# A change to a kernel

A Trainium2 kernel in raw Bass. Each change is traced through the code before it is run; then its result is given, and at the end why.

## The inputs

From the reference program:

~~~python
D_MODEL = 1024
BATCH = 1
SEQ = 512
DEPTH = 1
DEC_BATCH = 8
DEC_SEQ = 1
PAST_LEN = 512
PAGE_SIZE = 128
H_DIFF = 4
DH_DIFF = 64
H_DSA = 8
DH_DSA = 64
H_IDX = 8
DH_IDX = 64
TOPK_MAX = 256
N_GROUPS = 4
EXPERTS_PER_GROUP = 8
N_EXPERTS = N_GROUPS * EXPERTS_PER_GROUP
D_EXPERT = 512
TOP_K_EXPERTS = 2
ROPE_THETA = 10000.0
EPS = 1e-6
Q_BLOCK = 128
DSA_Q_BLOCK = 64
W_DIFF = H_DIFF * 2 * DH_DIFF
W_DSA = H_DSA * DH_DSA
W_IDX_Q = H_IDX * DH_IDX
SPLIT_SIZES = (W_DIFF, W_DIFF, W_DIFF, W_DSA, W_DSA, W_DSA, W_IDX_Q, DH_IDX, H_IDX, D_MODEL, D_MODEL)
P_TOTAL = 3 * W_DIFF + 3 * W_DSA + W_IDX_Q + DH_IDX + H_IDX + 2 * D_MODEL
kernel_name = 'diffattn_dsa_hiermoe_step'
~~~

The reference program's inputs, by name, type and shape:

~~~text
x_prompt: float32 [1, 512, 1024]
x_sample: float32 [8, 1, 1024]
cache_diff_k: float32 [1, 40, 128, 4, 2, 64]
cache_diff_v: float32 [1, 40, 128, 4, 128]
cache_dsa_k: float32 [1, 40, 128, 8, 64]
cache_dsa_v: float32 [1, 40, 128, 8, 64]
cache_idx_k: float32 [1, 40, 128, 64]
page_table: int32 [8, 4]
g_mix: float32 [1, 1024]
w_in: float32 [1, 1024, 5704]
g_q_diff: float32 [1, 64]
g_k_diff: float32 [1, 64]
lam_q1: float32 [1, 64]
lam_k1: float32 [1, 64]
lam_q2: float32 [1, 64]
lam_k2: float32 [1, 64]
g_subln: float32 [1, 128]
g_q_dsa: float32 [1, 64]
g_k_dsa: float32 [1, 64]
w_o_diff: float32 [1, 512, 1024]
w_o_dsa: float32 [1, 512, 1024]
w_out: float32 [1, 1024, 1024]
g_ffn: float32 [1, 1024]
w_group: float32 [1, 1024, 4]
w_router: float32 [1, 1024, 32]
w_gate: float32 [1, 32, 1024, 512]
w_up: float32 [1, 32, 1024, 512]
w_down: float32 [1, 32, 512, 1024]
~~~

## The kernel

This version passes the check below. Parts that the changes do not touch are left out, as marked.

~~~python
import concourse.bass as bass
from concourse import mybir
from contextlib import ExitStack
import numpy as np
F32, I32 = mybir.dt.float32, mybir.dt.int32
ALU = mybir.AluOpType
ACT = mybir.ActivationFunctionType
AX = mybir.AxisListType
D = 1024
KD = D // 128
SEQ, NS = 512, 8
NT = SEQ // 128
TILES = NT + 1
TOK = SEQ + NS
ROWS = [128] * NT + [NS]
H, DH = 8, 64
W = H * DH
NB = W // 128
PAGE, NPAGE = 128, 4
# ... lines 20 to 25 left out
NE = NG * EG
# ... lines 27 to 30 left out
EPS = 1e-6
LAM_INIT = 0.2
MASKED, TAKEN = -2.0e38, -3.0e38
C_ID, C_LT, C_ONE, C_CM = 0, 128, 256, 384
# ... lines 35 to 61 left out
        self.eng, self.sem, self.n = eng, sem, 0
# ... lines 63 to 78 left out
    return sum(is_turned(v) for v in UNITS[:u])
def normed_before(u):
    return sum(k in NORMED for k, _ in UNITS[:u])
def small_product(nc, bank, xT, w, steps):
    for j in range(steps):
        for g in range(NB):
            last = nc.tensor.matmul(bank[32 * g:32 * g + NS, 0:128], xT[:, j, 0:NS], w[:, j, 128 * g:128 * g + 128],
                                    start=j == 0, stop=j == steps - 1)
    return last
def normalise_inputs(nc, io, s):
    with ExitStack() as ctx:
# ... lines 90 to 94 left out
        sem = lambda n: ctx.enter_context(nc.semaphore("n_" + n))
        x_in, consts_in, x_sq, rms, x_scaled, turned, evicted, tables_in, chain = map(
# ... lines 97 to 159 left out
def project(nc, io, s):
    U = len(UNITS)
    with ExitStack() as ctx:
        sb = lambda n, sh, dt=F32: ctx.enter_context(nc.sbuf_tensor("p_" + n, sh, dt))
        ps = lambda n, sh: ctx.enter_context(nc.psum_tensor("p_" + n, sh, F32))
        sem = lambda n: ctx.enter_context(nc.semaphore("p_" + n))
# ... lines 166 to 184 left out
        xs = [ps(f"xs{n}", [128, W]) for n in range(2)]
# ... lines 186 to 204 left out
        def _(sp):
# ... lines 206 to 208 left out
            for b in range(NS):
                for n in range(NPAGE):
                    page = sp.value_load(ptab[0:1, b * NPAGE + n:b * NPAGE + n + 1], min_val=0, max_val=s.pool - 1)
                    sp.dma_start(pages_i[:, b, n, :], io["cache_idx_k"][0, page]).then_inc(pages_in, 16)
            for u, (k, i) in enumerate(UNITS):
                p = ROWS[i]
                if k in STORED:
                    sp.wait_ge(y_ready, u + 1)
                    dst = io["new_%s_%s" % (out_of[k], "p" if i < NT else "s")]
                    dst = dst[128 * i:128 * i + p] if i < NT else dst[:]
# ... lines 219 to 237 left out
        def _(pe):
            nt = ne = 0
            def turn(u):
                nonlocal nt
                if u < 0 or not is_turned(UNITS[u]):
                    return
                k, i = UNITS[u]
                p = ROWS[i]
                pe.wait_ge(y_ready, u + 1)
                if nt >= 2:
                    pe.wait_ge(turn_out, nt - 1)
                bank = tp[nt % 2]
                if k == "qi" and i == NT:
                    for h in range(H):
                        last = nc.tensor.transpose(bank[0:DH, NS * h:NS * h + NS], y[0:p, u % 4, DH * h:DH * h + DH], s.ident[0:p, 0:p])
                else:
                    for j in range(1 if k == "kw" else NB):
                        last = nc.tensor.transpose(bank[:, p * j:p * j + p], y[0:p, u % 4, 128 * j:128 * j + 128], s.ident[0:p, 0:p])
                last.then_inc(turned, 1)
                nt += 1
# ... lines 258 to 312 left out
        def _(act):
            ns = nt = nx = nz = 0
            for u in range(U + 2):
# ... lines 316 to 331 left out
                if v >= 0 and is_turned(UNITS[v]):
# ... lines 333 to 336 left out
                    if k == "kw":
                        ins = nc.scalar.copy(kiT[:, 128 * i:128 * i + 128] if i < NT else kiTs[:], bank[:, 0:p])
                    elif k == "qi" and i == NT:
                        act.wait_ge(blk0, 1)
                        ins = nc.scalar.copy(qblk[:].rearrange("d (b c) -> d b c", c=72)[:, :, 0:H],
                                             bank[0:DH, 0:NS * H].rearrange("d (h b) -> d b h", h=H))
                        ins.then_inc(blk0, 1)
                    else:
                        dst = (qiT if k == "qi" else s.T[k])[:, :, 128 * i:128 * i + p]
                        ins = nc.scalar.copy(dst, bank[:, 0:NB * p].rearrange("f (j t) -> f j t", j=NB))
# ... lines 347 to 390 left out
        def _(dve):
# ... lines 392 to 405 left out
            def finish(u):
# ... lines 407 to 423 left out
                if k == "kw":
                    n, hh = DH, 1
                    src = bank[0:p, 0:DH].unsqueeze(1)
                    cos, sin = s.rope[0:p, 0, i, :], s.rope[0:p, 1, i, :]
                elif k == "qi":
                    n, hh = W, H
                    src = heads(bank[0:p, :])
                    cos, sin = s.rope[0:p, 0, i, :], s.rope[0:p, 1, i, :]
                else:
# ... lines 433 to 439 left out
                    src = heads(t0[0:p, :])
                va = ta[0:p, 0:n].rearrange("p (h d) -> p h d", h=hh)
                vb = tb[0:p, 0:n].rearrange("p (h d) -> p h d", h=hh)
# ... lines 443 to 464 left out
            for u in range(U + 1):
# ... lines 466 to 469 left out
                for t, h in extras.get(u, ()):
# ... lines 471 to 475 left out
                    ins = nc.vector.scalar_tensor_tensor(acc[:], relu[:, nx % 2, 0:n], wi[:, t, h:h + 1],
# ... lines 477 to 506 left out
A_UNITS = [(t, kind, h) for t in range(NT) for kind in "ds" for h in range(H)]
JOBS = [(t, kind, h if kind == "s" else h // 2, n) for n, (t, kind, h) in enumerate(A_UNITS) if kind == "s" or h % 2]
JOB_OF = {n: next(q for q, j in enumerate(JOBS) if j[3] >= n) for n in range(len(A_UNITS))}
LAG = 3
def attend_prompt(nc, io, s):
    UN, JN = len(A_UNITS), len(JOBS)
    with ExitStack() as ctx:
        sb = lambda n, sh, dt=F32: ctx.enter_context(nc.sbuf_tensor("a_" + n, sh, dt))
        ps = lambda n, sh: ctx.enter_context(nc.psum_tensor("a_" + n, sh, F32))
        sem = lambda n: ctx.enter_context(nc.semaphore("a_" + n))
# ... lines 517 to 522 left out
        S = [ps(f"S{n}", [128, W]) for n in range(3)]
        T = [ps(f"T{n}", [128, W]) for n in range(2)]
        O = [ps(f"O{n}", [128, W]) for n in range(2)]
        OT = ps("OT", [128, W])
        (lams_in, lam_sum, lam_exp, chain, scored, max_ready, p_ready, combined, turned, copied, pv_done, o_sq, o_ms, o_rs,
         pool_chain, o_ready, o_turned, o_done) = map(sem, (
# ... lines 529 to 534 left out
        def _(sp):
            for n, l in enumerate(("lam_q1", "lam_q2", "lam_k1", "lam_k2")):
                sp.dma_start(lams[:, n, :], io[l].to_broadcast([128, DH])).then_inc(lams_in, 16)
            sp.dma_start(s.gsub[:], io["g_subln"].rearrange("a p -> p a"), allow_slow_non_contiguous=True).then_inc(lams_in, 16)
        @block.tensor
        def _(pe):
            def turn(q):
                t, kind, h, n = JOBS[q]
                if kind == "d":
                    pe.wait_ge(combined, pairs_before(n + 1))
                    src = mix[:, (pairs_before(n + 1) - 1) % 2, :]
                else:
                    pe.wait_ge(p_ready, n + 1)
                    src = prob[:, n % 4, :]
                if q >= 2:
                    pe.wait_ge(copied, q - 1)
                for b in range(t + 1):
                    last = nc.tensor.transpose(T[q % 2][:, 128 * b:128 * b + 128], src[:, 128 * b:128 * b + 128], s.ident[:])
                last.then_inc(turned, 1)
            def values(q):
                t, kind, h, n = JOBS[q]
                g = 2 * t + (kind == "s")
                pe.wait_ge(copied, q + 1)
                if h == 0 and g >= 2:
                    pe.wait_ge(o_ready, g - 1)
                w = W // (4 if kind == "d" else 8)
                for b in range(t + 1):
                    last = nc.tensor.matmul(O[g % 2][:, w * h:w * h + w], pT[:, q % 2, 128 * b:128 * b + 128],
                                            s.v[KQV[kind][2]][:, b, w * h:w * h + w], start=b == 0, stop=b == t)
                last.then_inc(pv_done, 1)
            def turn_output(g):
                pe.wait_ge(o_ready, g + 1)
# ... lines 567 to 573 left out
            for n in range(UN + LAG + 1):
                if n < UN:
                    t, kind, h = A_UNITS[n]
# ... lines 577 to 593 left out
        def _(act):
# ... lines 595 to 597 left out
            def copy(q):
                t = JOBS[q][0]
                act.wait_ge(turned, q + 1)
                if q >= 2:
                    act.wait_ge(pv_done, q - 1)
                nc.scalar.copy(pT[:, q % 2, 0:128 * (t + 1)], T[q % 2][:, 0:128 * (t + 1)]).then_inc(copied, 1)
            def square(g):
# ... lines 605 to 607 left out
                nc.scalar.activation(osq[:], O[g % 2][:], ACT.Square).then_inc(o_sq, 1)
            for n in range(UN + LAG + 1):
                if n < UN:
                    t, kind, h = A_UNITS[n]
                    act.wait_ge(max_ready, n + 1)
                    if n >= 4:
                        if A_UNITS[n - 4][1] == "d":
                            act.wait_ge(combined, pairs_before(n - 3) + (A_UNITS[n - 4][2] % 2 == 0))
                        else:
                            act.wait_ge(turned, JOB_OF[n - 4] + 1)
# ... lines 618 to 626 left out
        def _(pool):
            for t in range(NT):
                pool.wait_ge(o_ms, t + 1)
                if t:
                    pool.wait_ge(o_ready, 2 * t - 1)
                nc.gpsimd.tensor_scalar(ors[:], oms[:], 1.0 / (2 * DH), EPS, ALU.mult, ALU.add).then_inc(pool_chain, 1)
                pool.wait_ge(pool_chain, t + 1)
                nc.gpsimd.tensor_tensor(ors[:], ors[:], s.c[:, C_MH:C_MH + 4], ALU.pow).then_inc(o_rs, 1)
        @block.vector
        def _(dve):
# ... lines 637 to 644 left out
            def combine(n):
# ... lines 646 to 648 left out
                if m > 2:
                    q2 = [q for q, j in enumerate(JOBS) if j[1] == "d"][m - 3]
                    dve.wait_ge(turned, q2 + 1)
# ... lines 652 to 656 left out
            def output(g):
                t, d = g // 2, g % 2 == 0
                if d:
                    dve.wait_ge(o_sq, t + 1)
                    nc.vector.tensor_reduce(oms[:], osq[:].rearrange("p (h e) -> p h e", h=4), AX.X, ALU.add).then_inc(o_ms, 1)
                    dve.wait_ge(o_rs, t + 1)
# ... lines 663 to 670 left out
                nc.vector.tensor_tensor(on[:, g % 2, :].rearrange("p (h e) -> p h e", e=w), O[g % 2][:].rearrange("p (h e) -> p h e", e=w),
                                        bcast(scale, w, 2), ALU.mult).then_inc(o_ready, 1)
            def output_turned(g):
                t, d = g // 2, g % 2 == 0
                dve.wait_ge(o_turned, g + 1)
                dst = s.oT["ds"[g % 2]][:, :, 128 * t:128 * t + 128]
                src = OT[:].rearrange("p (j q) -> p j q", j=NB)
                if d:
                    nc.vector.tensor_scalar(dst, src, s.gsub[:], None, ALU.mult).then_inc(o_done, 1)
                else:
                    nc.vector.tensor_copy(dst, src).then_inc(o_done, 1)
            q = 0
            for n in range(UN + LAG + 1):
                if n < UN:
                    t, kind, h = A_UNITS[n]
# ... lines 686 to 689 left out
                    mask = s.sel[t][:] if kind == "s" and t else s.c[:, C_E - w:C_E]
                    link(nc.vector.tensor_tensor_reduce(out=masked[:, n % 3, 0:w], in0=S[n % 3][:, 0:w], in1=mask, scale=1.0, scalar=-3.4e38,
# ... lines 692 to 695 left out
                while q < JN and JOBS[q][3] <= n - LAG:
                    q += 1
                    for g in [g for g in range(2 * NT) if last_job[g] == q - 3]:
                        output(g)
                    for g in [g for g in range(2 * NT) if last_job[g] == q - 5]:
                        output_turned(g)
            for g in [g for g in range(2 * NT) if last_job[g] > JN - 3]:
                output(g)
            for g in [g for g in range(2 * NT) if last_job[g] > JN - 5]:
                output_turned(g)
PASSES = [(k, c) for c in range(2) for k in range(2)]
SLOTS_A = len(PASSES) * NT
# ... lines 708 to 722 stand in the diff
        sb = lambda n, sh, dt=F32: ctx.enter_context(nc.sbuf_tensor("g_" + n, sh, dt))
        ps = lambda n, sh: ctx.enter_context(nc.psum_tensor("g_" + n, sh, F32))
        sem = lambda n: ctx.enter_context(nc.semaphore("g_" + n))
# ... lines 726 to 738 stand in the diff
        nk, nkh, snew = sb("nk", [NS, 2, H]), sb("nkh", [R, 2, H]), sb("snew", [R, 2])
        sc, pr, selb = sb("sc", [R, PAST + 1]), sb("pr", [R, PAST + 1]), sb("selb", [R, PAST + 1])
        aT = dict(d=sb("aTd", [128, NPAGE, R // 2]), s=sb("aTs", [128, NPAGE, R]))
        aN = dict(d=sb("aNd", [NS, R // 2]), s=sb("aNs", [NS, R]))
        dg = sb("dg", [R, R])
# ... lines 744 to 750 stand in the diff
             "wo_in made g_exp y_read chain merged_ready turned mt_out summed x_done ptab_in sel_up sel_read nk_ready nk_up "
# ... lines 752 to 778 stand in the diff
                pool.dma_start(wo[k][:], io[name][0].rearrange("(j p) c -> p j c", p=128)).then_inc(wo_in, 16)
            nc.gpsimd.memset(mh[:], -0.5).then_inc(mh_ready, 1)
            for q in range(2):
                pool.wait_ge(made, made_after(q))
                off = OFF[("gd", "gs")[q]] + W
                pool.dma_start(s.w[:, q], io["w_in"][0][:, off:off + W].rearrange("(j p) c -> p j c", p=128)).then_inc(w_more[q], 16)
            for h in range(2):
                pool.wait_ge(made, made_after(2 + h))
                pool.dma_start(s.w[:, h], io["w_out"][0][:, W * h:W * h + W].rearrange("(j p) c -> p j c", p=128)).then_inc(w_more[h], 16)
            pool.wait_ge(mh_ready, 1)
            pool.wait_ge(orr_ready, 1)
# ... lines 790 to 796 stand in the diff
                f = m - RING
                if f >= 0:
                    if PRODUCTS[f][2] == "g":
                        pe.wait_ge(g_exp, exps(f + 1))
                    else:
                        pe.wait_ge(y_read, reads(f + 1))
                bank = ring[m % RING]
                if r == "g":
                    if i == 0:
                        pe.wait_ge(*((s.w_in[q], 80) if q < 2 else (w_more[q - 2], 16)))
                    x, w, steps = s.xT, s.w[:, q % 2], KD
                else:
                    if m < 2 or m == 10:
                        pe.wait_ge(wo_in, 32)
                    x, w, steps = s.oT["ds"[k]], wo[k][:, :, W * c:W * c + W], NB
                if i == NT:
                    last = small_product(nc, bank, x[:, :, SEQ:TOK], w, steps)
                else:
# ... lines 815 to 872 stand in the diff
                if b == NS - 1:
                    for j in range(NB):
                        rhs = aN[k][:].rearrange("q (b j w) -> q b j w", b=NS, w=w)[:, :, j, :]
                        last = nc.tensor.matmul(O[:, w * NS * j:w * NS * (j + 1)].rearrange("p (b w) -> p b w", w=w),
                                                s.row["v" + k][:, 128 * j:128 * j + 128], rhs, start=False, stop=j == NB - 1,
                                                skip_group_check=True)
                    last.then_inc(o_ready, 1)
# ... lines 880 to 895 stand in the diff
                        nq += 1
                if sl == 1:
# ... lines 898 to 906 stand in the diff
                    for n in range(NPAGE):
                        last = nc.tensor.transpose(P[0:R, 128 * n:128 * n + 128], sT[k][:, n, :], s.ident[:])
                    last.then_inc(sc_ready, 1)
                if sl - 1 in SOFTMAX_AT:
                    i = "ds".index(SOFTMAX_AT[sl - 1])
                    pe.wait_ge(weights, 2 * i + 2)
# ... lines 913 to 928 stand in the diff
                q, i, r = PRODUCTS[m]
                act.wait_ge(made, m + 1)
                bank = ring[m % RING]
                if i < NT:
                    n = exps(m) - q
                    if n >= 2:
                        act.wait_ge(y_read, n - 1)
                    nc.scalar.activation(gate[:, n % 2, :], bank[:], ACT.Sigmoid).then_inc(g_exp, 1)
                else:
# ... lines 938 to 963 stand in the diff
            v = nc.vector
            def merge_tile(q, i):
                k, c = PASSES[q]
                m = m_of[(q, i, "g")]
                n = NT * q + i
# ... lines 969 to 999 stand in the diff
            def largest(k):
                i = "ds".index(k)
                dve.wait_ge(sc_ready, i + 1)
                if k == "d":
                    link(v.tensor_copy(sc[:, 0:PAST], P[0:R, :]))
                    link(v.tensor_copy(sc[:, PAST:PAST + 1], snew[:, i:i + 1]))
                else:
                    link(v.tensor_tensor(sc[:, 0:PAST], P[0:R, :], selb[:, 0:PAST], ALU.add))
                    link(v.tensor_tensor(sc[:, PAST:PAST + 1], snew[:, i:i + 1], selb[:, PAST:PAST + 1], ALU.add))
                link(v.tensor_reduce(mx[:, i:i + 1], sc[:], AX.X, ALU.max))
                v.tensor_scalar(nb[:, i:i + 1], mx[:, i:i + 1], -DH ** -0.5, None, ALU.mult).then_inc(max_ready, 1)
            def weigh(k):
                i = "ds".index(k)
                dve.wait_ge(p_ready, i + 1)
                link(v.reciprocal(cf[:, i:i + 1], sm[:, i:i + 1]))
                if k == "d":
                    link(v.tensor_scalar(mx[:, 0:1], s.neglam[0:R, :], -1.0, None, ALU.add))
                    link(v.tensor_tensor(mx[:, 0:1], mx[:, 0:1], s.c[0:R, C_PAR:C_PAR + 1], ALU.mult))
                    link(v.tensor_scalar(mx[:, 0:1], mx[:, 0:1], 1.0, None, ALU.add))
                    link(v.tensor_tensor(cf[:, 0:1], cf[:, 0:1], mx[:, 0:1], ALU.mult))
                v.tensor_scalar(pr[:], pr[:], cf[:, i:i + 1], None, ALU.mult).then_inc(weights, 1)
                dve.wait_ge(weights, 2 * i + 1)
                v.tensor_scalar(dg[:], s.ident[0:R, 0:R], pr[:, PAST:PAST + 1], None, ALU.mult).then_inc(weights, 1)
            def weights_turned(k):
                dve.wait_ge(p_turned, 1 + "ds".index(k))
                if k == "d":
                    link(v.tensor_reduce(aT[k][:], P[:, 0:NPAGE * R].rearrange("p (n h c) -> p n h c", n=NPAGE, c=2), AX.X, ALU.add))
                    v.tensor_reduce(aN[k][:], P[0:NS, 256:256 + R].rearrange("p (h c) -> p h c", c=2), AX.X, ALU.add).then_inc(a_ready, 1)
                else:
                    link(v.tensor_copy(aT[k][:], P[:, 0:NPAGE * R].rearrange("p (n h) -> p n h", n=NPAGE)))
                    v.tensor_copy(aN[k][:], P[0:NS, 256:256 + R]).then_inc(a_ready, 1)
            dve.wait_ge(sel_up, 1)
            link(v.tensor_copy(selb[:, 0:PAST], P[0:R, :]))
            link(v.tensor_copy(selb[:, PAST:PAST + 1], O[0:R, 0:1]))
            dve.sem_inc(sel_read, 1)
            for i, k in enumerate("ds"):
                link(v.tensor_tensor(prod[0:NS, :], s.row["q" + k][:], s.row["k" + k][:], ALU.mult))
# ... lines 1037 to 1092 stand in the diff
        ps = lambda n, sh: ctx.enter_context(nc.psum_tensor("r_" + n, sh, F32))
        sem = lambda n: ctx.enter_context(nc.semaphore("r_" + n))
        sq = sb("sq", [128, D])
        ms, rs = sb("ms", [128, TILES]), sb("rs", [128, TILES])
        hn = sb("hn", [128, 2, KD, 128])
        hT = sb("hT", [128, 2, KD, 128])
        wr = sb("wr", [128, KD, NG + NE])
        L = sb("L", [128, TILES, NG + NE])
        T = [ps(f"T{n}", [128, 4, 128]) for n in range(2)]
        LG = ps("LG", [128, TILES, 64])
        RK, CT, TB = ps("RK", [128, TILES, NE]), ps("CT", [128, NE]), ps("TB", [CAP, NBLK])
# ... lines 1104 to 1114 left out
        O = [sm(f"O{k}", TILES, NE) for k in range(2)]
# ... lines 1116 to 1118 left out
        row, over = sm("row", TILES, NE), sm("over", TILES, NE)
# ... lines 1120 to 1124 left out
        stored = [sem(f"stored{n}") for n in range(2)]
        (wr_in, x_sq, pool_chain, rms, hn_ready, turned, hT_ready, logits, chain, gd, gx, ranked, counted, cdone, tab_in,
         tabled, elx, wx) = map(sem, ("wr_in x_sq pool_chain rms hn_ready turned hT_ready logits chain gd gx ranked counted "
# ... lines 1128 to 1130 left out
        def _(sp):
            sp.dma_start(s.gffn[:], io["g_ffn"][0].rearrange("(p j) -> p j", j=KD)).then_inc(wr_in, 16)
            sp.dma_start(wr[:, :, 0:NG], io["w_group"][0].rearrange("(p j) c -> p j c", j=KD)).then_inc(wr_in, 16)
            sp.dma_start(wr[:, :, NG:NG + NE], io["w_router"][0].rearrange("(p j) c -> p j c", j=KD)).then_inc(wr_in, 16)
            for e in range(2):
                for n, wt in enumerate(("w_gate", "w_up", "w_down")):
# ... lines 1137 to 1153 left out
        def _(pool):
            for i, p in enumerate(ROWS):
                pool.wait_ge(x_sq, i + 1)
                nc.gpsimd.tensor_scalar(rs[0:p, i:i + 1], ms[0:p, i:i + 1], 1.0 / D, EPS, ALU.mult, ALU.add).then_inc(pool_chain, 1)
                pool.wait_ge(pool_chain, i + 1)
                nc.gpsimd.tensor_tensor(rs[0:p, i:i + 1], rs[0:p, i:i + 1], s.c[0:p, C_MH:C_MH + 1], ALU.pow).then_inc(rms, 1)
        @block.tensor
        def _(pe):
            pe.wait_ge(wr_in, 48)
            for i, p in enumerate(ROWS):
                pe.wait_ge(hn_ready, i + 1)
                for h in range(2):
# ... lines 1166 to 1169 left out
                    last.then_inc(turned, 1)
# ... lines 1171 to 1189 left out
        def _(dve):
# ... lines 1191 to 1195 left out
            for i, p in enumerate(ROWS):
                dve.wait_ge(rms, i + 1)
                if i >= 2:
                    dve.wait_ge(turned, 2 * (i - 1))
# ... lines 1200 to 1202 left out
                for h in range(2):
                    dve.wait_ge(turned, 2 * i + h + 1)
# ... lines 1205 to 1240 left out
            v.tensor_tensor(C[:], O[0][:], O[1][:], ALU.add).then_inc(cdone, 1)
# ... lines 1242 to 1271 left out
            dve.sem_inc(tab_in, 1)
# ... lines 1273 to 1281 left out
def experts(nc, io, s):
    with ExitStack() as ctx:
        sb = lambda n, sh, dt=F32: ctx.enter_context(nc.sbuf_tensor("e_" + n, sh, dt))
        ps = lambda n, sh: ctx.enter_context(nc.psum_tensor("e_" + n, sh, F32))
        sem = lambda n: ctx.enter_context(nc.semaphore("e_" + n))
# ... lines 1287 to 1294 left out
        (x_turned, xT_out, g_done, u_done, gated, chain, a_ready, a_turned, aT_out, d_done, y_out, idx_ready, x_started, idx_seen) = map(sem, (
# ... lines 1296 to 1473 left out
def combine_experts(nc, io, s):
    with ExitStack() as ctx:
        sem = lambda n: ctx.enter_context(nc.semaphore("c_" + n))
# ... lines 1477 to 1487 left out
        def _(dve):
            for i, p in enumerate(ROWS):
                dve.wait_ge(rows_in[i], 32)
                xs = s.x[0:p, i, :]
# ... lines 1492 to 1495 left out
        def _(sp):
            for i, p in enumerate(ROWS):
                sp.wait_ge(done, i + 1)
                dst = io["y_p"][128 * i:128 * i + p, :] if i < NT else io["y_s"]
# ... lines 1500 to 1503 left out
def step_kernel(nc, io):
# ... lines 1505 to 1510 left out
    def tensors(stack, prefix):
        return lambda n, sh, dt=F32: stack.enter_context(nc.sbuf_tensor(prefix + n, sh, dt))
    with ExitStack() as top:
        sb = tensors(top, "k_")
        s.x = sb("x", [128, TILES, D])
        s.c = sb("c", [128, C_END])
        s.ident = s.c[:, C_ID:C_LT]
# ... lines 1518 to 1522 left out
            s.oT = {k: sb("oT" + k, [128, NB, TOK]) for k in "ds"}
            s.neglam, s.gsub = sb("neglam", [128, 1]), sb("gsub", [128, 1])
            s.row = {k: sb("row" + k, [NS, W]) for k in NORMED + ("vs", "vd")}
# ... lines 1526 to 1559 left out
def kernel(**inputs):
# ... lines 1561 to 1566 left out
    io = {n[3:]: nc.dram_tensor(n, a.shape, mybir.dt.from_np(a.dtype), kind="ExternalInput").ap() for n, a in arrays.items()}
    for name, shape, _ in OUTPUTS:
        io[name] = nc.dram_tensor("out_" + name, shape, F32, kind="ExternalOutput").ap()
# ... lines 1570 to 1572 left out
~~~

## The check

Each version is built for the chip and then run in the instruction-level simulator with its race detector on. The run must end, and the outputs must be finite and agree with the reference within bounds. A version can fail by a data race, a semaphore race, a deadlock, NaN or inf, wrong values, a read of memory that it has not written, or a refusal by the build. The simulator fills memory that was never written with NaN and refuses most reads of bytes that still belong to an earlier tile.

## Change 1, to the kernel above

~~~diff
--- before.py
+++ after.py
@@ -708,15 +708,27 @@
 RING = 3
 PRODUCTS = [(q, i, r) for q in range(4) for i, r in [(i, r) for i in range(NT) for r in "gy"] + [(NT, "g")]]
 PRODUCTS += [(q, NT, "y") for q in range(4)]
-PLACES = 8
+PLACES = 4
 CACHE = dict(kd="cache_diff_k", ks="cache_dsa_k", vd="cache_diff_v", vs="cache_dsa_v")
-KEYS_AT = {sl: ("kd", [sl]) for sl in range(8)} | {8 + b: ("ks", [b]) for b in range(8)}
-VALUES_AT = {10: ("vd", [0, 1]), 11: ("vd", [2]), 12: ("vd", [3]), 13: ("vd", [4, 5]), 14: ("vd", [6]), 15: ("vd", [7]),
-             18: ("vs", [0, 1, 2, 3]), 19: ("vs", [4, 5, 6, 7])}
-SOFTMAX_AT = {8: "d", 16: "s"}
-PAGES = [(c, b, n) for sl in range(SLOTS_A + NT) for c, bs in [at[sl] for at in (KEYS_AT, VALUES_AT) if sl in at]
-         for b in bs for n in range(NPAGE)]
-K_PAGES, V_PAGES = ([m for m, pg in enumerate(PAGES) if pg[0][0] == x] for x in "kv")
+KEYS_AT, VALUES_AT = {}, {}
+for _k, _first, _counts in (("kd", 0, (2, 1, 2, 1, 2)), ("ks", 5, (1, 2, 1, 2, 2))):
+    for _n, _c in enumerate(_counts):
+        KEYS_AT[_first + _n] = (_k, list(range(sum(_counts[:_n]), sum(_counts[:_n]) + _c)))
+for _b in range(NS // 2):
+    VALUES_AT[7 + _b] = ("vd", [2 * _b, 2 * _b + 1])
+    VALUES_AT[12 + _b] = ("vs", [2 * _b, 2 * _b + 1])
+SOFTMAX_AT = {5: "d", 10: "s"}
+OD_AT = 11
+PAGES = []
+for _sl in range(SLOTS_A):
+    _v, _vb = VALUES_AT.get(_sl, ("", []))
+    _k, _kb = KEYS_AT.get(_sl, ("", []))
+    PAGES += [(c, b, n) for c, bs in ((_v, _vb[:1]), (_k, _kb), (_v, _vb[1:])) for b in bs for n in range(NPAGE)]
+PAGES = {x: [pg for pg in PAGES if pg[0][0] == x] for x in "kv"} | dict(all=PAGES)
+OUT_TILES = [0, 1, NT, 2, 3]
+OUT = [("turn", 0, 0), ("turn", 0, 1), ("turn", 1, 0), ("turn", 1, 1), ("sum", 0, 0), ("branches", NT, 0), ("sum", 1, 0), ("sum", 0, 1),
+       ("turn", NT, 0), ("turn", NT, 1), ("sum", 1, 1), ("turn", 2, 0), ("turn", 2, 1), ("sum", NT, 0), ("sum", NT, 1),
+       ("turn", 3, 0), ("turn", 3, 1), ("sum", 2, 0), ("sum", 2, 1), ("sum", 3, 0), ("sum", 3, 1)]
 def merge(nc, io, s):
     R = NS * H
     with ExitStack() as ctx:
@@ -726,13 +738,12 @@
         wo = [sb("wo" + k, [128, NB, D]) for k in "ds"]
         merged = sb("merged", [128, NT, D])
         merged_s = sb("merged_s", [NS, D])
-        mT = sb("mT", [128, KD, 128])
         gate = sb("gate", [128, 2, W])
         gate_s = sb("gate_s", [NS, 4, W])
         branch = sb("branch", [128, W])
         ring = [ps(f"ring{n}", [128, W]) for n in range(RING)]
         B = [ps(f"B{n}", [128, W]) for n in range(2)]
-        page = sb("page", [128, PLACES, W])
+        page = dict(k=sb("page_k", [128, PLACES, W]), v=sb("page_v", [128, PLACES, W]))
         ptab = sb("ptab", [1, NS * NPAGE], I32)
         prod = sb("prod", [128, W])
         sT = {k: sb("sT" + k, [128, NPAGE, R]) for k in "ds"}
@@ -744,7 +755,9 @@
         mx, nb, sm, cf = (sb(n, [R, 2]) for n in ("mx", "nb", "sm", "cf"))
         od, oq, orr, orx = (sb(n, [128, NB * NS]) for n in ("od", "oq", "orr", "orx"))
         mh = sb("mh", [128, NB * NS])
-        QB, P, O = ps("QB", [128, W]), ps("P", [128, W]), ps("O", [128, W])
+        mT = [page["k"][:, 2 * n:2 * n + 2, :].rearrange("p a (j q) -> p (a j) q", j=4) for n in range(2)]
+        S0, P, O = ps("S0", [128, W]), ps("P", [128, W]), ps("O", [128, W])
+        S = [S0, P]
         (wo_in, made, g_exp, y_read, chain, merged_ready, turned, mt_out, summed, x_done, ptab_in, sel_up, sel_read, nk_ready, nk_up,
          nk_read, qb_ready, k_used, sT_ready, sc_ready, max_ready, p_ready, weights, p_turned, a_ready, v_used, o_ready, od_read,
          oq_ready, o_sum, orr_ready, o_rs, oT_ready, gates_s, ms_ready, mh_ready) = map(sem, (
@@ -752,27 +765,27 @@
              "nk_read qb_ready k_used sT_ready sc_ready max_ready p_ready weights p_turned a_ready v_used o_ready od_read "
              "oq_ready o_sum orr_ready o_rs oT_ready gates_s ms_ready mh_ready").split())
         w_more = [sem(f"w_more{n}") for n in range(2)]
-        page_in = [sem(f"page_in{n}") for n in range(PLACES)]
+        page_in = {x: [sem(f"page_in_{x}{n}") for n in range(PLACES)] for x in "kv"}
         block = ctx.enter_context(nc.Block())
         made_after = lambda q: 9 * (q + 1)
         exps = lambda m: sum(r == "g" for _, _, r in PRODUCTS[:m])
         reads = lambda m: sum(r == "y" for _, _, r in PRODUCTS[:m])
         m_of = {pr_: m for m, pr_ in enumerate(PRODUCTS)}
+        upto = lambda kind, i, h: [st for st in OUT if st[0] == kind].index((kind, i, h)) + 1
+        before = lambda i, n: OUT_TILES[OUT_TILES.index(i) - n]
         @block.sync
         def _(sp):
             sp.dma_start(ptab[:], io["page_table"].rearrange("b n -> (b n)").unsqueeze(0)).then_inc(ptab_in, 16)
             sp.wait_ge(ptab_in, 16)
             ids = [sp.value_load(ptab[0:1, x:x + 1], min_val=0, max_val=s.pool - 1) for x in range(NS * NPAGE)]
-            for m, (c, b, n) in enumerate(PAGES):
+            for c, b, n in PAGES["all"]:
+                x = c[0]
+                m = PAGES[x].index((c, b, n))
                 if m >= PLACES:
-                    f = m - PLACES
-                    if PAGES[f][0][0] == "k":
-                        sp.wait_ge(k_used, K_PAGES.index(f) + 1)
-                    else:
-                        sp.wait_ge(v_used, V_PAGES.index(f) + 1)
+                    sp.wait_ge(k_used if x == "k" else v_used, m - PLACES + 1)
                 src = io[CACHE[c]][0, ids[NPAGE * b + n]]
                 src = src.rearrange("p h c d -> p (h c d)") if c == "kd" else src.rearrange("p h d -> p (h d)")
-                sp.dma_start(page[:, m % PLACES, :], src).then_inc(page_in[m % PLACES], 16)
+                sp.dma_start(page[x][:, m % PLACES, :], src).then_inc(page_in[x][m % PLACES], 16)
         @block.gpsimd
         def _(pool):
             for k, name in enumerate(("w_o_diff", "w_o_dsa")):
@@ -790,7 +803,6 @@
             nc.gpsimd.tensor_tensor(orx[:], orr[:], mh[:], ALU.pow).then_inc(o_rs, 1)
         @block.tensor
         def _(pe):
-            nbank = 0
             def product(m):
                 q, i, r = PRODUCTS[m]
                 k, c = PASSES[q][0], PASSES[q][1]
@@ -815,58 +827,51 @@
                     for j in range(steps):
                         last = nc.tensor.matmul(bank[:], x[:, j, 128 * i:128 * i + 128], w[:, j, :], start=j == 0, stop=j == steps - 1)
                 last.then_inc(made, 1)
-            def bank_free():
-                m = nbank - 2
-                if m >= 0:
-                    i, r = m // 4, m % 4
-                    if r < 2:
-                        pe.wait_ge(mt_out, 2 * i + r + 1)
-                    else:
-                        pe.wait_ge(x_done, 2 * i + r - 1)
-            def project_out(i):
-                nonlocal nbank
+            def turn(i, h):
                 p = ROWS[i]
                 src = merged[:, i] if i < NT else merged_s[:]
-                if i < NT:
+                if i == NT:
+                    pe.wait_ge(ms_ready, 1)
+                else:
                     pe.wait_ge(merged_ready, NT + i + 1)
-                else:
-                    pe.wait_ge(ms_ready, 1)
-                for h in range(2):
-                    bank_free()
-                    for j in range(4):
-                        last = nc.tensor.transpose(B[nbank % 2][:, 128 * j:128 * j + p], src[:, 128 * (4 * h + j):128 * (4 * h + j) + 128],
-                                                   s.ident[0:p, 0:p])
-                    last.then_inc(turned, 1)
-                    nbank += 1
-                for h in range(2):
-                    bank_free()
-                    pe.wait_ge(mt_out, 2 * i + 2)
-                    if i == 0:
-                        pe.wait_ge(w_more[h], 32)
-                    if i == NT:
-                        last = small_product(nc, B[nbank % 2], mT[:], s.w[:, h], KD)
-                    else:
-                        for j in range(KD):
-                            last = nc.tensor.matmul(B[nbank % 2][:], mT[:, j, :], s.w[:, h, j, :], start=j == 0, stop=j == KD - 1)
-                    last.then_inc(summed, 1)
-                    nbank += 1
+                if i == 0:
+                    pe.wait_ge(k_used, len(PAGES["k"]))
+                else:
+                    pe.wait_ge(mt_out, upto("turn", before(i, 1), h))
+                for j in range(4):
+                    last = nc.tensor.transpose(B[h][:, 128 * j:128 * j + p], src[:, 128 * (4 * h + j):128 * (4 * h + j) + 128],
+                                               s.ident[0:p, 0:p])
+                last.then_inc(turned, 1)
+            def summing(i, h):
+                pe.wait_ge(mt_out, upto("turn", i, 1))
+                if i == 0:
+                    pe.wait_ge(w_more[h], 32)
+                else:
+                    pe.wait_ge(x_done, upto("sum", before(i, 1), h))
+                x = mT[OUT_TILES.index(i) % 2]
+                if i == NT:
+                    last = small_product(nc, S[h], x, s.w[:, h], KD)
+                else:
+                    for j in range(KD):
+                        last = nc.tensor.matmul(S[h][:], x[:, j, :], s.w[:, h, j, :], start=j == 0, stop=j == KD - 1)
+                last.then_inc(summed, 1)
             def queries(n, c, b):
-                if n:
-                    pe.wait_ge(k_used, NPAGE * n)
-                nc.tensor.matmul(QB[:], s.ident[0:NS, b:b + 1].to_broadcast([NS, 128]), s.row["q" + c[1]][:],
+                if n >= 2:
+                    pe.wait_ge(k_used, NPAGE * (n - 1))
+                nc.tensor.matmul(B[n % 2][:], s.ident[0:NS, b:b + 1].to_broadcast([NS, 128]), s.row["q" + c[1]][:],
                                  start=True, stop=True).then_inc(qb_ready, 1)
             def values(c, b):
                 k, w = c[1], 1 if c[1] == "d" else 2
                 if b == 0:
                     pe.wait_ge(a_ready, 1 + "ds".index(k))
                     if k == "s":
-                        pe.wait_ge(orr_ready, 1)
+                        pe.wait_ge(oq_ready, 1)
                 for n in range(NPAGE):
-                    m = PAGES.index((c, b, n))
-                    pe.wait_ge(page_in[m % PLACES], 16 * (m // PLACES + 1))
+                    m = PAGES["v"].index((c, b, n))
+                    pe.wait_ge(page_in["v"][m % PLACES], 16 * (m // PLACES + 1))
                     for j in range(NB):
                         col = w * (NS * j + b)
-                        last = nc.tensor.matmul(O[:, col:col + w], page[:, m % PLACES, 128 * j:128 * j + 128],
+                        last = nc.tensor.matmul(O[:, col:col + w], page["v"][:, m % PLACES, 128 * j:128 * j + 128],
                                                 aT[k][:, n, w * (4 * b + j):w * (4 * b + j) + w], start=b == n == j == 0, stop=False,
                                                 skip_group_check=True)
                     last.then_inc(v_used, 1)
@@ -880,16 +885,21 @@
             nc.tensor.matmul(P[0:R, :], s.c[0:NS, C_E:C_ET], s.sel_s[:, 0:PAST], start=True, stop=True)
             nc.tensor.matmul(O[0:R, 0:1], s.c[0:NS, C_E:C_ET], s.sel_s[:, PAST:PAST + 1], start=True, stop=True).then_inc(sel_up, 1)
             nq = m = 0
-            for sl in range(SLOTS_A + NT):
-                if sl < SLOTS_A:
+            for sl in range(SLOTS_A):
+                if sl == SLOTS_A - 1:
+                    turn(0, 0)
+                    turn(0, 1)
+                v, vb = VALUES_AT.get(sl, ("", []))
+                product(m)
+                if vb:
+                    if sl == min(VALUES_AT):
+                        pe.wait_ge(nk_read, 1)
+                    values(v, vb[0])
+                product(m + 1)
+                m += 2
+                if sl % NT == NT - 1:
                     product(m)
-                    product(m + 1)
-                    m += 2
-                    if sl % NT == NT - 1:
-                        product(m)
-                        m += 1
-                else:
-                    project_out(sl - SLOTS_A)
+                    m += 1
                 if sl in KEYS_AT:
                     for b in KEYS_AT[sl][1]:
                         queries(nq, KEYS_AT[sl][0], b)
@@ -898,9 +908,12 @@
                     pe.wait_ge(sel_read, 1)
                     pe.wait_ge(nk_ready, 1)
                     nc.tensor.matmul(O[0:R, 16:32], s.c[0:NS, C_E:C_ET], nk[:].rearrange("b c h -> b (c h)"), start=True, stop=True).then_inc(nk_up, 1)
-                if sl == SLOTS_A:
+                if vb:
+                    values(v, vb[1])
+                if sl == OD_AT + 1:
                     pe.wait_ge(oq_ready, 1)
-                    nc.tensor.matmul(O[:, 256:256 + NB * NS], s.c[:, C_ONE:C_CM], oq[:], start=True, stop=True).then_inc(o_sum, 1)
+                    pe.wait_ge(a_ready, 2)
+                    nc.tensor.matmul(P[:, 384:384 + NB * NS], s.c[:, C_ONE:C_CM], oq[:], start=True, stop=True).then_inc(o_sum, 1)
                 if sl in SOFTMAX_AT:
                     k = SOFTMAX_AT[sl]
                     pe.wait_ge(sT_ready, 1 + "ds".index(k))
@@ -913,16 +926,18 @@
                     for n in range(NPAGE):
                         nc.tensor.transpose(P[:, 64 * n:64 * n + R], pr[:, 128 * n:128 * n + 128], s.ident[0:R, 0:R])
                     nc.tensor.matmul(P[0:NS, 256:256 + R], s.c[0:R, C_ET:C_HM], dg[:], start=True, stop=True).then_inc(p_turned, 1)
-                if sl in VALUES_AT:
-                    if sl == 10:
-                        pe.wait_ge(nk_read, 1)
-                    for b in VALUES_AT[sl][1]:
-                        values(VALUES_AT[sl][0], b)
-            pe.wait_ge(oT_ready, 3)
-            while m < len(PRODUCTS):
-                product(m)
-                m += 1
-            project_out(NT)
+            for what, i, h in OUT[2:]:
+                if what == "turn":
+                    turn(i, h)
+                elif what == "sum":
+                    if (i, h) == (0, 1):
+                        pe.wait_ge(orr_ready, 1)
+                    summing(i, h)
+                else:
+                    pe.wait_ge(oT_ready, 3)
+                    while m < len(PRODUCTS):
+                        product(m)
+                        m += 1
         @block.scalar
         def _(act):
             def exp(m):
@@ -938,26 +953,29 @@
                     for g in range(NB):
                         ins = nc.scalar.activation(gate_s[:, q, 128 * g:128 * g + 128], bank[32 * g:32 * g + NS, 0:128], ACT.Sigmoid)
                     ins.then_inc(g_exp, 1)
-            def copies(i):
+            def copy(i, h):
                 p = ROWS[i]
-                for h in range(2):
-                    act.wait_ge(turned, 2 * i + h + 1)
-                    if i:
-                        act.wait_ge(summed, 2 * i)
-                    nc.scalar.copy(mT[:, 4 * h:4 * h + 4, 0:p], B[h][:].rearrange("p (j q) -> p j q", j=4)[:, :, 0:p]).then_inc(mt_out, 1)
-            for sl in range(SLOTS_A + NT):
+                act.wait_ge(turned, upto("turn", i, h))
+                if OUT_TILES.index(i) >= 2:
+                    act.wait_ge(summed, max(upto("sum", before(i, 2), e) for e in range(2)))
+                x = mT[OUT_TILES.index(i) % 2]
+                nc.scalar.copy(x[:, 4 * h:4 * h + 4, 0:p], B[h][:].rearrange("p (j q) -> p j q", j=4)[:, :, 0:p]).then_inc(mt_out, 1)
+            for sl in range(SLOTS_A):
+                if sl == SLOTS_A - 1:
+                    act.wait_ge(k_used, len(PAGES["k"]))
+                    copy(0, 0)
+                    copy(0, 1)
                 if sl - 1 in SOFTMAX_AT:
                     i = "ds".index(SOFTMAX_AT[sl - 1])
                     act.wait_ge(max_ready, i + 1)
                     nc.scalar.activation(pr[:], sc[:], ACT.Exp, bias=nb[:, i:i + 1], scale=DH ** -0.5, accum_out=sm[:, i:i + 1]).then_inc(p_ready, 1)
-                if sl < SLOTS_A:
-                    q, i = divmod(sl, NT)
-                    exp(m_of[(q, i, "g")])
-                    if i == NT - 1:
-                        exp(m_of[(q, NT, "g")])
-                else:
-                    copies(sl - SLOTS_A)
-            copies(NT)
+                q, i = divmod(sl, NT)
+                exp(m_of[(q, i, "g")])
+                if i == NT - 1:
+                    exp(m_of[(q, NT, "g")])
+            for what, i, h in OUT[2:]:
+                if what == "turn":
+                    copy(i, h)
         @block.vector
         def _(dve):
             link = Chain(dve, chain)
@@ -969,31 +987,32 @@
                 dve.wait_ge(g_exp, exps(m + 1))
                 g = gate[:, n % 2, :]
                 dve.wait_ge(made, m + 2)
+                if k and NT * c + i:
+                    dve.wait_ge(merged_ready, NT * c + i)
                 dst = merged[:, i, W * c:W * c + W]
                 v.tensor_tensor(branch[:] if k else dst, ring[(m + 1) % RING][:], g, ALU.mult).then_inc(y_read, 1)
                 if k:
                     dve.wait_ge(y_read, n + 1)
                     v.tensor_tensor(dst, dst, branch[:], ALU.add).then_inc(merged_ready, 1)
-            def add_x(i):
-                p = ROWS[i]
-                for h in range(2):
-                    dve.wait_ge(summed, 2 * i + h + 1)
-                    if i < NT:
-                        xs = s.x[:, i, W * h:W * h + W]
-                        v.tensor_tensor(xs, B[h][:], xs, ALU.add).then_inc(x_done, 1)
-                    else:
-                        for g in range(NB):
-                            xs = s.x[0:NS, NT, W * h + 128 * g:W * h + 128 * g + 128]
-                            ins = v.tensor_tensor(xs, B[h][32 * g:32 * g + NS, 0:128], xs, ALU.add)
-                        ins.then_inc(x_done, 1)
+            def add_x(i, h):
+                dve.wait_ge(summed, upto("sum", i, h))
+                if i < NT:
+                    xs = s.x[:, i, W * h:W * h + W]
+                    v.tensor_tensor(xs, S[h][:], xs, ALU.add).then_inc(x_done, 1)
+                else:
+                    for g in range(NB):
+                        xs = s.x[0:NS, NT, W * h + 128 * g:W * h + 128 * g + 128]
+                        ins = v.tensor_tensor(xs, S[h][32 * g:32 * g + NS, 0:128], xs, ALU.add)
+                    ins.then_inc(x_done, 1)
             def keys(c, b):
                 k = c[1]
-                dve.wait_ge(qb_ready, NS * "ds".index(k) + b + 1)
+                nq = NS * "ds".index(k) + b
+                dve.wait_ge(qb_ready, nq + 1)
                 for n in range(NPAGE):
-                    m = PAGES.index((c, b, n))
-                    dve.wait_ge(page_in[m % PLACES], 16 * (m // PLACES + 1))
-                    v.tensor_tensor(prod[:], page[:, m % PLACES, :], QB[:], ALU.mult).then_inc(k_used, 1)
-                    dve.wait_ge(k_used, K_PAGES.index(m) + 1)
+                    m = PAGES["k"].index((c, b, n))
+                    dve.wait_ge(page_in["k"][m % PLACES], 16 * (m // PLACES + 1))
+                    v.tensor_tensor(prod[:], page["k"][:, m % PLACES, :], B[nq % 2][:], ALU.mult).then_inc(k_used, 1)
+                    dve.wait_ge(k_used, m + 1)
                     link(v.tensor_reduce(sT[k][:, n, H * b:H * b + H], prod[:].rearrange("p (h d) -> p h d", h=H), AX.X, ALU.add))
                 if b == NS - 1:
                     dve.sem_inc(sT_ready, 1)
@@ -1037,56 +1056,55 @@
                 link(v.tensor_reduce(nk[:, i, :], prod[0:NS, :].rearrange("p (h d) -> p h d", h=H), AX.X, ALU.add))
             dve.sem_inc(nk_ready, 1)
             jb = lambda ap: ap.rearrange("p (j b) -> p j b", j=NB)
-            for sl in range(SLOTS_A + NT):
+            for sl in range(SLOTS_A):
                 if sl - 1 in SOFTMAX_AT:
                     largest(SOFTMAX_AT[sl - 1])
                 if sl - 2 in SOFTMAX_AT:
                     weights_turned(SOFTMAX_AT[sl - 2])
-                if sl < SLOTS_A:
-                    merge_tile(*divmod(sl, NT))
-                elif sl > SLOTS_A:
-                    add_x(sl - SLOTS_A - 1)
+                if sl == OD_AT:
+                    dve.wait_ge(o_ready, 1)
+                    link(v.tensor_copy(od[:], O[:, 0:NB * NS]))
+                    v.tensor_tensor(oq[:], od[:], od[:], ALU.mult).then_inc(oq_ready, 1)
+                if sl == OD_AT + 2:
+                    dve.wait_ge(o_sum, 1)
+                    v.tensor_scalar(orr[:], P[:, 384:384 + NB * NS], 1.0 / (2 * DH), EPS, ALU.mult, ALU.add).then_inc(orr_ready, 1)
+                if sl == OD_AT + 3:
+                    dve.wait_ge(o_rs, 1)
+                    link(v.tensor_scalar(orr[:], orx[:], s.gsub[:], None, ALU.mult))
+                    v.tensor_tensor(s.oT["d"][:, :, SEQ:TOK], jb(od[:]), jb(orr[:]), ALU.mult).then_inc(oT_ready, 1)
+                if sl - 1 in SOFTMAX_AT:
+                    weigh(SOFTMAX_AT[sl - 1])
+                merge_tile(*divmod(sl, NT))
                 if sl == 2:
                     dve.wait_ge(nk_up, 1)
                     link(v.tensor_tensor(nkh[:], O[0:R, 16:32].rearrange("r (c h) -> r c h", c=2), bcast(s.c[0:R, C_HM:C_IOTA], 2, 1), ALU.mult))
                     link(v.tensor_reduce(snew[:], nkh[:], AX.X, ALU.add))
                     dve.sem_inc(nk_read, 1)
-                if sl - 1 in SOFTMAX_AT:
-                    weigh(SOFTMAX_AT[sl - 1])
                 if sl in KEYS_AT:
                     for b in KEYS_AT[sl][1]:
                         keys(KEYS_AT[sl][0], b)
-                if sl == SLOTS_A:
-                    dve.wait_ge(o_ready, 1)
-                    link(v.tensor_copy(od[:], O[:, 0:NB * NS]))
-                    v.tensor_tensor(oq[:], od[:], od[:], ALU.mult).then_inc(oq_ready, 1)
-                if sl == SLOTS_A + 1:
-                    dve.wait_ge(o_sum, 1)
-                    v.tensor_scalar(orr[:], O[:, 256:256 + NB * NS], 1.0 / (2 * DH), EPS, ALU.mult, ALU.add).then_inc(orr_ready, 1)
-                if sl == SLOTS_A + 2:
-                    dve.wait_ge(o_rs, 1)
-                    link(v.tensor_scalar(orr[:], orx[:], s.gsub[:], None, ALU.mult))
-                    v.tensor_tensor(s.oT["d"][:, :, SEQ:TOK], jb(od[:]), jb(orr[:]), ALU.mult).then_inc(oT_ready, 1)
             dve.wait_ge(o_ready, 2)
             for c in range(2):
                 r = 64 * c
                 v.tensor_copy(s.oT["s"][r:r + 64, :, SEQ:TOK],
                               O[r:r + 64, 0:2 * NB * NS].rearrange("p (j b c) -> p j b c", j=NB, c=2)[:, :, :, c]).then_inc(oT_ready, 1)
-            add_x(NT - 1)
-            for q, (k, c) in enumerate(PASSES):
-                m = m_of[(q, NT, "y")]
-                dve.wait_ge(made, m + 1)
-                dst = merged_s[:, W * c:W * c + W]
-                for g in range(NB):
-                    cols = slice(128 * g, 128 * g + 128)
-                    ins = v.tensor_tensor((branch[0:NS, :] if k else dst)[:, cols], ring[m % RING][32 * g:32 * g + NS, 0:128],
-                                          gate_s[:, q, cols], ALU.mult)
-                ins.then_inc(y_read, 1)
-                dve.wait_ge(y_read, reads(m + 1))
-                if k:
-                    link(v.tensor_tensor(dst, dst, branch[0:NS, :], ALU.add))
-            dve.sem_inc(ms_ready, 1)
-            add_x(NT)
+            for what, i, h in OUT:
+                if what == "sum":
+                    add_x(i, h)
+                elif what == "branches":
+                    for q, (k, c) in enumerate(PASSES):
+                        m = m_of[(q, NT, "y")]
+                        dve.wait_ge(made, m + 1)
+                        dst = merged_s[:, W * c:W * c + W]
+                        for g in range(NB):
+                            cols = slice(128 * g, 128 * g + 128)
+                            ins = v.tensor_tensor((branch[0:NS, :] if k else dst)[:, cols], ring[m % RING][32 * g:32 * g + NS, 0:128],
+                                                  gate_s[:, q, cols], ALU.mult)
+                        ins.then_inc(y_read, 1)
+                        dve.wait_ge(y_read, reads(m + 1))
+                        if k:
+                            link(v.tensor_tensor(dst, dst, branch[0:NS, :], ALU.add))
+                    dve.sem_inc(ms_ready, 1)
 def route(nc, io, s):
     with ExitStack() as ctx:
         sb = lambda n, sh, dt=F32: ctx.enter_context(nc.sbuf_tensor("r_" + n, sh, dt))
~~~

### Trace

1. The hunks in order.
   - Constants: `PLACES` goes from 8 to 4. `KEYS_AT`, `VALUES_AT` and `SOFTMAX_AT` are rebuilt, and `OD_AT = 11` is new. `PAGES` becomes a dict of k, v and all; `OUT_TILES` and `OUT` are new.
   - Buffers: `mT` is now two views over `page["k"]`, and `page` is split into k and v. PSUM `QB` becomes `S0`, with `S = [S0, P]`.
   - Sync queue: page DMAs wait on `k_used` or `v_used`, with `page_in` per kind.
   - PE: `project_out` splits into `turn` and `summing`. `queries` alternates over `B`, values are interleaved between products, and the o_sum matmul moves to `P[:, 384:416]`.
   - ACT: `copy(i, h)` follows `OUT`, and tile 0 is copied in slot 15.
   - DVE: a `merged_ready` wait enters `merge_tile`. The od, orr and oT work moves into slots 11, 13 and 14, and `weigh` comes before `merge_tile`.
   - The gpsimd body is unchanged.

2. Schedules. kd rows take slots 0-4 (2,1,2,1,2) and ks rows slots 5-9 (1,2,1,2,2), eight rows each. vd takes slots 7-10 and vs slots 12-15, two rows each. That gives 64 k pages and 64 v pages. The split page buffers total 8 places of 2 KiB, as before, and the old 4 KiB `mT` is gone. PSUM is ring 3, B 2, S0, P and O: 8 banks.

3. Can a page be overwritten early? The DMA for page m waits for its pool's use count m-3, which is reached when page m-4 has been consumed. k page 4 waits `k_used` 1; k page 63 waits 60. `page_in[x][m % 4]` is waited at 16*(m//4+1), and the next load into that place follows the consumer, so the increments cannot mix. In slot 7 the sync order is v row 0, ks row 3, v row 1. Row 1 needs `v_used` 1 to 4, which `values(v, vb[0])` supplies before row 1 is wanted. Closed.

4. Bank B under `queries`. Row n writes `B[n % 2]` after `k_used` 4(n-1), when row n-2 is finished. For n=8 in slot 5 it waits 28, met by DVE keys in slot 4. `turn(0, h)` waits `k_used` 64. Closed.

5. Bank P. Slot 5 writes scores, which DVE slot 6 reads. In slot 6 PE waits `weights` 2 and then writes the turned weights; DVE reads them in slot 7 and gives `a_ready` 1. Slots 10, 11 and 12 repeat this for s. The o_sum matmul in slot 12 waits `a_ready` 2, so every earlier read of P is over. Closed.

6. Bank O. `values("vd", 0)` in slot 7 waits `a_ready` 1 and `nk_read` 1 (DVE slot 2). Row 7 ends in PE slot 10, giving `o_ready` 1. DVE slot 11 copies O to `od` through `link`, then gives `oq_ready`. `values("vs", 0)` in slot 12 waits `oq_ready` 1 before its start matmul. Closed.

7. Does moving `weigh` before `merge_tile` stall slots 6 or 11? DVE slot 6 needs `sc_ready` 1 from the end of PE slot 5 and then `p_ready` 1. ACT slot 6 issues that exponential before its gate exp, waiting only `max_ready` 1. PE's slot 5 products need ring readers from slot 4 or earlier. Slot 11 is the same with s. No stall.

8. `merge_tile` and `branch`. For q=1, i=1 the new wait is `merged_ready` 1; for q=3, i=0 it is 4. Both match the previous use of `branch`. Closed.

9. The od chain across engines. DVE slot 13 waits `o_sum` 1 (PE slot 12) and gives `orr_ready` 1. DVE slot 14 (`sl == OD_AT + 3`) then runs `dve.wait_ge(o_rs, 1)`, before `merge_tile(3, 2)`. Who gives `o_rs`? Only `nc.gpsimd.tensor_tensor(orx[:], orr[:], mh[:], ALU.pow).then_inc(o_rs, 1)`. Ahead of it in the pool's stream stand two w_more loops. The second has `pool.wait_ge(made, made_after(2 + h))`: 27 for h=0 and 9*4 = 36 for h=1. So `o_rs` cannot rise until `made` is 36.

10. When does `made` reach 36? One increment follows each product, so product 35 must finish. Pass 3 occupies 27..35: 27 g0, 28 y0, 29 g1, 30 y1, 31 g2, 32 y2, 33 g3, 34 y3, 35 is `(3, NT, "g")`. Product 35 is issued in PE slot 15, since 15 % 4 == 3. Its ring check takes f = 35-3 = 32, a "y", so `pe.wait_ge(y_read, reads(33))` = 4*3+3 = 15.

11. When is `y_read` 15? DVE gives one per `merge_tile`: slots 0..13 give 14, and the fifteenth comes from slot 14's `merge_tile(3, 2)`. In the changed loop that stands after the `o_rs` wait. Could another increment fill in? The only other `y_read` increments are in the "branches" step, after the slot loop. Could other products raise `made`? Products 36-39 are issued after 35 on the same queue. Neither escapes.

12. The cycle is DVE slot 14 waits `o_rs`; the pool waits `made` 36; PE product 35 waits `y_read` 15; DVE slot 14 would give it. PE may stop even sooner, since the v pages are a separate condition, but that cannot release the cycle. In the old code the `o_rs` wait was at `SLOTS_A + 2`, after all sixteen merges, so `made` could reach 36 first.

13. Remaining places. `mT` lies over k places 0-1 and 2-3, written after `k_used` 64. That count is incremented by the DVE multiply that reads the last page, so the read is over. `S[1]` is P: `summing(0, 1)` waits `orr_ready` 1, after the last P read. `w_more[h]` 32 is waited on the first summing of each h. These are sound, but the output stage lies behind the cycle.

14. Weighing: slots 0 to 13 show no unordered access in the printed lines. The wait cycle at DVE slot 14 depends on no timing, so it is met on every schedule. The forecast is a hang, with DVE, gpsimd and PE waiting on one another.

Verdict before the run: it deadlocks (chance of passing: 2 in 100).

### Result

The version deadlocked.

~~~text
DeadlockException: Deadlock detected!
simulate(): machine quiescent with 48 timeline(s) still parked — deadlock:
  core 0 I-4987: parked on SemWait { wait: SyncWait { sync_type: semaphore, id: 159, ant_name: Some("g_made"), wait_mode: sem_ge_imm, wait_value: Some(36), wait_reg: None }, receive_overhead_ns: 8 }
  core 0 I-5700: parked on SemWait { wait: SyncWait { sync_type: semaphore, id: 161, ant_name: Some("g_y_read"), wait_mode: sem_ge_imm, wait_value: Some(15), wait_reg: None }, receive_overhead_ns: 29 }
  core 0 I-6095: parked on SemWait { wait: SyncWait { sync_type: semaphore, id: 159, ant_name: Some("g_made"), wait_mode: sem_ge_imm, wait_value: Some(36), wait_reg: None }, receive_overhead_ns: 8 }
[cut]
~~~

## Trying a fix

Steps 9 to 12 found it: `g_y_read` 15 is PE's product 35; the `g_made` 36 waits fit gpsimd's second `w_out` load and ACT's last exp. DVE's `o_rs` wait lies in the cut. `o_rs` must precede `made` 36; reordering gpsimd keeps DVE's new slots.

~~~diff
--- before.py
+++ after.py
@@ -796,10 +796,10 @@
                 off = OFF[("gd", "gs")[q]] + W
                 pool.dma_start(s.w[:, q], io["w_in"][0][:, off:off + W].rearrange("(j p) c -> p j c", p=128)).then_inc(w_more[q], 16)
+            pool.wait_ge(mh_ready, 1)
+            pool.wait_ge(orr_ready, 1)
+            nc.gpsimd.tensor_tensor(orx[:], orr[:], mh[:], ALU.pow).then_inc(o_rs, 1)
             for h in range(2):
                 pool.wait_ge(made, made_after(2 + h))
                 pool.dma_start(s.w[:, h], io["w_out"][0][:, W * h:W * h + W].rearrange("(j p) c -> p j c", p=128)).then_inc(w_more[h], 16)
-            pool.wait_ge(mh_ready, 1)
-            pool.wait_ge(orr_ready, 1)
-            nc.gpsimd.tensor_tensor(orx[:], orr[:], mh[:], ALU.pow).then_inc(o_rs, 1)
         @block.tensor
         def _(pe):
~~~

The power now needs only `mh_ready` and `orr_ready`, given in DVE slot 13 from PE slot 12, so slot 14 can reach its merge and `y_read` 15. The `w_out` loads now follow `orr_ready`, but `w_more` 32 is first awaited after slot 15, so no new cycle forms; their `made` guards stay. No buffer or count changes. The output stage, never reached before, could hide a second fault, though its waits follow `OUT` consistently. Chance of passing: 88 in 100.

The patched version passed the check.

The run confirms that the patched version passes the check; it was not run on a chip. The patch cures the fault. It orders more than the cycle requires: the h=0 output-weight load waited only for `made` 27, and now waits for `orr_ready` too. The forecast's "needs only `mh_ready` and `orr_ready`" is too narrow: the `w_in` loop's waits for `made` 9 and 18 still stand ahead of the power, though PE's slot 12 comes after both counts. Its "never reached before" is too wide: PE's turns and ACT's copies of tile 0 stand in slot 15, ahead of the waits at which the failing run parked.

## Why change 1 failed

The deciding rule comes from the code: a group of waits never ends when each needs an increment that stands behind another of them. Before the change, the sixteen merges ahead of DVE's `o_rs` wait kept gpsimd's late power harmless. A chip would hang too, since the debugging page of the Trainium skill names an unsatisfiable set of semaphore waits as a cause of hangs; not run.

The trace in hindsight. Steps 9 to 11 decided it, and they hold. The doubt in step 12, "PE may stop even sooner", is settled: a `y_read` wait at 15 is parked, so PE got as far as product 35. The patched version keeps the page split, banks and output order that steps 3 to 8 and 13 examined, and its pass agrees with them in the simulator. That includes the output stage, of which the failing run reached only tile 0's turns and copies. Step 13's "the output stage lies behind the cycle" is too wide by those: they stand in slot 15 ahead of product 35 and of ACT's last exp.

To carry over. When a change moves a consumer's wait earlier in one engine's loop, list every wait that stands ahead of its producer on the producer's own queue, and check that none of them needs, directly or through other engines, work placed after the moved wait.
